# A change to a kernel

A Trainium2 kernel in Tile. Each change is traced through the code before it is run; then its result is given, and at the end why.

## The inputs

From the reference program:

~~~python
D_MODEL = 1024
BATCH = 1
SEQ = 1024
DEPTH = 2
N_MIXERS = 4
DN_ALPHA = (2.0 * DEPTH) ** 0.25
DN_BETA = (8.0 * DEPTH) ** -0.25
LN_EPS = 1e-5
GDN_HEADS = 8
GDN_DK = D_MODEL // GDN_HEADS
GDN_DV = D_MODEL // GDN_HEADS
GDN_CONV = 4
GDN_CHUNK = 64
RET_HEADS = 4
RET_DK = D_MODEL // RET_HEADS
RET_DV = 2 * D_MODEL // RET_HEADS
RET_CHUNK = 128
RET_ROPE_BASE = 10000.0
GMLP_CHUNK = 128
GMLP_WIDTH = 2 * D_MODEL
GMLP_GROUPS = 8
SB_HEADS = 16
SB_DH = D_MODEL // SB_HEADS
SB_BLOCK = 128
FFN_HIDDEN = ((8 * D_MODEL // 3 + 255) // 256) * 256
FFN_CONV = 3
kernel_name = 'hybrid_interleaved_gdn_ret_gmlp_sb_trunk'
F32 = jnp.float32
_drawn_inputs = setup_inputs
def setup_inputs(seed: int = 0) -> dict:
    key = jax.random.key(seed)
    ks = jax.random.split(key, 32)
    D, F = D_MODEL, FFN_HIDDEN
    def nrm(i, shape, scale):
        return jax.random.normal(ks[i], shape, F32) * scale
    gdn_qkv = 2 * GDN_HEADS * GDN_DK + GDN_HEADS * GDN_DV
    gdn_in = gdn_qkv + GDN_HEADS * GDN_DV + 2 * GDN_HEADS
    ret_in = 2 * RET_HEADS * RET_DK + 2 * RET_HEADS * RET_DV
    a_vals = jax.random.uniform(ks[14], (GDN_HEADS,), F32, 1.0, 16.0)
    dt = jnp.exp(jax.random.uniform(ks[15], (GDN_HEADS,), F32, math.log(1e-3), math.log(1e-1)))
    return {
        'x': nrm(0, (BATCH, SEQ, D), 1.0),
        'c': nrm(1, (BATCH, D), 1.0),
        'cond_w': nrm(2, (D, D), D ** -0.5),
        'cond_b': nrm(3, (D,), 0.01),
        'ada_w': nrm(4, (DEPTH, D, 6 * D), 0.1 * D ** -0.5),
        'ada_b': nrm(5, (DEPTH, 6 * D), 0.01),
        'ln_g': 1.0 + nrm(6, (DEPTH, 2, D), 0.02),
        'ln_b': nrm(7, (DEPTH, 2, D), 0.02),
        'ffn_up': nrm(8, (DEPTH, D, 2 * F), D ** -0.5),
        'ffn_conv_w': nrm(9, (DEPTH, FFN_CONV, F), FFN_CONV ** -0.5),
        'ffn_conv_b': nrm(10, (DEPTH, F), 0.01),
        'ffn_down': nrm(11, (DEPTH, F, D), DN_BETA * F ** -0.5),
        'gdn_w_in': nrm(12, (D, gdn_in), D ** -0.5),
        'gdn_conv_w': nrm(13, (GDN_CONV, gdn_qkv), GDN_CONV ** -0.5),
        'gdn_a_log': jnp.log(a_vals),
        'gdn_dt_bias': dt + jnp.log(-jnp.expm1(-dt)),
        'gdn_norm_w': 1.0 + nrm(16, (GDN_DV,), 0.02),
        'gdn_w_out': nrm(17, (GDN_HEADS * GDN_DV, D), DN_BETA * (GDN_HEADS * GDN_DV) ** -0.5),
        'ret_w_in': nrm(18, (D, ret_in), D ** -0.5),
        'ret_w_out': nrm(19, (RET_HEADS * RET_DV, D), DN_BETA * (RET_HEADS * RET_DV) ** -0.5),
        'gmlp_w_in': nrm(20, (D, 2 * GMLP_WIDTH), D ** -0.5),
        'gmlp_ln_g': 1.0 + nrm(21, (GMLP_WIDTH,), 0.02),
        'gmlp_ln_b': nrm(22, (GMLP_WIDTH,), 0.02),
        'gmlp_w_s': nrm(23, (GMLP_GROUPS, GMLP_CHUNK, GMLP_CHUNK), GMLP_CHUNK ** -0.5),
        'gmlp_b_s': 1.0 + nrm(24, (GMLP_GROUPS, GMLP_CHUNK), 0.01),
        'gmlp_w_out': nrm(25, (GMLP_WIDTH, D), DN_BETA * GMLP_WIDTH ** -0.5),
        'sb_w_in': nrm(26, (D, 3 * D), D ** -0.5),
        'sb_w_out': nrm(27, (D, D), DN_BETA * D ** -0.5),
    }
def setup_inputs(seed=0):
    import zlib
    import numpy as np
    out = dict(_drawn_inputs(seed))
    spreads = {}
    factors = {'cond_b': 32.393, 'ada_b': 4.77, 'ffn_conv_b': 8.0, 'gdn_norm_w': 22.961}
    for name, (base, spread) in spreads.items():
        noise = np.random.default_rng([zlib.crc32(name.encode()), seed]).standard_normal(out[name].shape)
        drawn = base * np.exp(spread * noise) if base else spread * noise
        out[name] = __import__('jax').numpy.asarray(drawn.astype(out[name].dtype))
    for name, factor in factors.items():
        out[name] = (out[name] * factor).astype(out[name].dtype)
    return out
~~~

## The kernel

This version passes the check below. Parts that the changes do not touch are left out, as marked.

~~~python
import math
from contextlib import ExitStack, nullcontext
import numpy as np
import concourse.bass as bass
from concourse import mybir
from concourse._compat import with_exitstack
F32 = mybir.dt.float32
F32R = mybir.dt.float32r
AF = mybir.ActivationFunctionType
ALU = mybir.AluOpType
AX = mybir.AxisListType
P = 128
D = 1024
S = 1024
KT = D // P
HALF = 512
NCH = S // P
GH = 8
RH = 4
# ... lines 20 to 23 left out
ALPHA = 4.0 ** 0.25
BAL = {"r11": 0, "r12": 0, "r22": 0, "rS1": 0, "rS2": 0, "rS3": 0, "rS4": 0, "rw21": 0, "rwT1": 0, "rwT2": 0, "rwT3": 0, "rwT4": 0, "rn": 0, "rh": 1, "011": 0, "012": 0, "022": 0, "0S1": 0, "0S2": 0, "0S3": 0, "0S4": 0, "0w21": 0, "0wT1": 0, "0wT2": 0, "0wT3": 0, "0wT4": 0, "0n": 1, "0h": 0, "f11": 0, "f12": 0, "f22": 0, "fS1": 0, "fS2": 0, "fS3": 0, "fS4": 0, "fw21": 0, "fwT1": 0, "fwT2": 0, "fwT3": 0, "fwT4": 0, "fn": 1, "fh": 0, "gw": 99, "gh": 0, "gn": 3, "b1": 0, "b2": 0, "b3": 0, "b4": 0, "bT": 0, "ba": 0, "rw11": 0, "rw22": 0, "0w11": 0, "0w22": 0, "fw11": 0, "fw22": 0}
LN_EPS = 1e-5
@with_exitstack
def trunk_kernel(ctx: ExitStack, tc, A):
    nc = tc.nc
    pe, act, dve, pool, sp = nc.tensor, nc.scalar, nc.vector, nc.gpsimd, nc.sync
    cp = ctx.enter_context(tc.tile_pool(name="cp", bufs=1))
    sb = ctx.enter_context(tc.tile_pool(name="sb", bufs=1))
# ... lines 33 to 39 stand in the diff
        if tag in ("qkv", "auh"):
            return tl(tag, [P, HALF], dt, name), tl(tag, [P, HALF], dt, name)
        t = tl(tag, [P, 2, HALF], dt, name)
        return t[:, 0], t[:, 1]
    def ct(name, shape, dt=F32):
        return cp.tile(shape, dt, tag=name, name=name)
    def acc_tile():
        return ps.tile([P, HALF], F32, tag="acc", name="acc", bufs=4)
    def mm_tile():
        return ps.tile([P, HALF], F32, tag="mm", name="mm", bufs=2)
    def sc_tile():
        return ps.tile([P, HALF], F32, tag="sc", name="sc", bufs=2)
    def acc4():
        return [acc_tile(), acc_tile(), acc_tile(), acc_tile()]
# ... lines 54 to 57 left out
    def v4(ap):
        return ap.rearrange("p (c f) -> p c f", f=P)
    def flat(ap):
        return ap.rearrange("p a b -> p (a b)")
    def hs(half):
        return slice(half * HALF, (half + 1) * HALF)
    xs = [dr.tile([S, D], F32, tag=f"xs{i}", name=f"xs{i}") for i in range(3)]
    oTd = [dr.tile([GH, P, S], F32, tag="oTd0", name="oTd0")]
    def split(dst_h, dst_l, src, eng=dve):
        act.activation(dst_h, src, AF.Copy)
# ... lines 68 to 73 left out
    def load_w(src, tags=("wh", "wl"), raw="wr", eng=dve):
        wr = tl(raw, [P, D])
        anchor["w"] = sp.dma_start(wr, src)
        wh = tl(tags[0], [P, D], F32R, name="wh")
        wl = tl(tags[1], [P, D], F32R, name="wl")
        split(wh, wl, wr, eng)
        return kn(wh), kn(wl)
    def mm3(acc, w, k, hl, first, last, mm=pe.matmul):
        wh, wl = w
        mm(acc, wl[:, k], hl[0], start=first, stop=False)
        mm(acc, wh[:, k], hl[1], start=False, stop=False)
        mm(acc, wh[:, k], hl[0], start=False, stop=last)
    bg, pend = [], []
    bg_ps = [None]
    bg_tag = ["wr"]
    def bg_step(tile=mm_tile):
# ... lines 90 to 92 left out
        while pend and (pend[0][0] <= 0 or not bg):
            pend.pop(0)[1]()
            if not bg:
                break
        if bg:
            nxt = bg.pop(0)()
            if nxt:
                pend.append(list(nxt))
    rowq, rowp = [], []
    def row_step():
        if rowp:
            rowp.pop()()
        if rowq:
            nxt = rowq.pop(0)()
            if nxt:
                rowp.append(nxt[1])
    def gemm_feat(src, hT_, step=True):
        w = load_w(src)
        accs = [acc_tile() for _ in hT_]
# ... lines 112 to 114 left out
        if step:
            bg_step(acc_tile)
        return accs
    cT = ct("cT", [P, KT])
    sp.dma_start(cT, A["cT"])
    dtb = ct("dtb", [P, GH])
    sp.dma_start(dtb, A["gdn_dt_bias"].to_broadcast([P, GH]))
    nea = ct("nea", [P, GH])
    sp.dma_start(nea, A["gdn_a_log"].to_broadcast([P, GH]))
    act.activation(nea, nea, AF.Exp)
# ... lines 125 to 127 left out
    mhalf = ct("mhalf", [P, NCH])
    pool.memset(mhalf, -0.5)
    phalf = ct("phalf", [P, NCH])
    pool.memset(phalf, 0.5)
    def col_sum(a, n, tile):
        pt = tile()
# ... lines 134 to 160 left out
    pt = col_sum(a0, NV, mm_tile)
# ... lines 162 to 177 left out
    def bg_ada(i, j, kind):
        box = {}
        def unit(nh, kp):
            wr = tl(bg_tag[0], [P, 2, HALF], name="mvw")
# ... lines 182 to 220 left out
    def fold(i, which, ln_idx):
# ... lines 222 to 224 left out
        scale = ct(f"fs{i}{which}", [P, KT])
# ... lines 226 to 230 left out
    def build_one(tag, xts, scale, shift, f, eng=dve):
        pt = mm_tile()
# ... lines 233 to 235 left out
        act.activation(tmp, pt, AF.Identity, bias=shift[:, f:f + 1], scale=scale[:, f:f + 1])
# ... lines 237 to 239 left out
    def build_hT(tag, xts, scale, shift, fr=range(KT)):
        return [build_one(tag, xts, scale, shift, f) for f in fr]
    def load_row(src, half, t, key=None, tag="lane"):
# ... lines 243 to 258 left out
    def proj_ln(half, nk, get_hl, wsrc, xsrc, G, key=None, final=None, hooks=(), per=2, tag="lane", done=None):
# ... lines 260 to 267 left out
        def mmt(acc, t, hl, w, kk, first, last):
            sl = slice(t * P, (t + 1) * P)
            wh, wl = w
# ... lines 271 to 274 left out
        for nh in range(2):
            accs = acc4()
            tail = []
# ... lines 278 to 355 left out
    def ln_hooks(half, xts, tag, vecs2, out, dst, key, npool=0):
# ... lines 357 to 360 left out
    def build_T(B, xts, scale, shift, tags):
        tags = dict(zip(("T1", "T2", "T3", "T4", "22"), tags))
        tags["12"] = tags["T1"]
        for nm in tags:
            B[nm] = [None] * 4
        def put(nm, k, src, eng=dve):
# ... lines 367 to 389 left out
        def rest():
            for k in range(4):
                t1, b22 = raw[k]
# ... lines 393 to 404 left out
    norm_w = vcol("norm_w")
# ... lines 406 to 414 left out
        act.activation(oh, acc, AF.Copy, scale=w[:, 3:4])
# ... lines 416 to 419 left out
    feats = {}
    ssq = {}
# ... lines 422 to 424 left out
        for half in range(2):
# ... lines 426 to 441 left out
    first = [None, GH, GH + 1, 0]
# ... lines 443 to 447 left out
    def load_first(n):
        ti = first[n]
# ... lines 450 to 494 left out
    xT = {}
    def turn(half, f):
        pt = mm_tile()
# ... lines 498 to 548 left out
        xT[0, f] = turn(0, f)
# ... lines 550 to 582 left out
    def first_out(n, half, acc):
        ti = first[n]
        if ti is None:
            t = tl("cv", [P, 516], name="ab")
            act.activation(t[0:AB, 0:HALF], acc[0:AB], AF.Copy)
            abh.append(t)
            return
        if half == 0:
            feats[ti] = two("qkv", F32, "qkv")
        prevs[ti] = conv_half(ti, acc, half, feats[ti], prevs.get(ti))
    for half in range(2):
# ... lines 594 to 596 left out
    act.activation(m_lowr, m_low, AF.Copy)
    def c64(name, dt=F32):
        return ct(name, [P, NCH, GH], dt)
    U, DT, R, St = {}, {}, {}, {}
# ... lines 601 to 604 left out
    events = {}
# ... lines 606 to 612 left out
    def pm(out, lhsT, rhs, start=True, stop=True, cost=0.216):
        pq(pe.matmul(out, lhsT, rhs, start=start, stop=stop), cost)
    def ptr(out, src):
        pq(pe.transpose(out, src, ident), 0.109)
    def after_ev(*names):
        return ("ev", names)
    def emit(name, lat=0.0):
        events[name] = clk[0] + lat
    def run(todo):
        pin[0] = None
        live_streams = [[pr, g, 0.0, None] for pr, g in todo]
        while live_streams:
            best = None
            nxt = None
            for s in live_streams:
                if s[3] is not None:
# ... lines 629 to 631 left out
                    elif all(n in events for n in s[3]):
                        s[2], s[3] = max(events[n] for n in s[3]), None
# ... lines 634 to 638 left out
                elif nxt is None or s[2] < nxt:
                    nxt = s[2]
            if best is None:
                assert nxt is not None, [(s[1].__name__, s[1].gi_frame.f_lineno, s[3], free) for s in live_streams]
# ... lines 643 to 647 left out
            elif isinstance(r, list):
                live_streams += [[pr, g, clk[0], None] for pr, g in r]
            elif isinstance(r, tuple):
                best[3] = r[1]
            elif callable(r):
                best[3] = r
            else:
                best[2] = clk[0] + r
    def fx(ti, n):
# ... lines 657 to 663 stand in the diff
        free[tag] -= n
    def give(tag, n):
        free[tag] += n
    g64, beta, sp1, negc = [c64(nm) for nm in ("g64", "beta", "sp1", "negc")]
    gh64, gl64 = c64("gh64", F32R), c64("gl64", F32R)
    eg = ct("eg", [P, 3, NCH, GH])
    egc, edl, egl = eg[:, 0], eg[:, 1], eg[:, 2]
    def gates():
        for q4 in range(2):
            pt = mm_tile()
            for c in range(4):
                pq(pe.transpose(pt[:, c * P:c * P + AB], abh[q4][0:AB, c * P:(c + 1) * P], ident[0:AB, 0:AB]), 0.109)
            pv = v4(pt)
            cs = slice(q4 * 4, (q4 + 1) * 4)
            ab = tl("sm2", [P, 4, 2 * GH], name="ab")
            dve.tensor_copy(ab, pv[:, :, 0:2 * GH])
            dve.tensor_tensor(ab, pv[:, :, 2 * GH:4 * GH], ab, ALU.add)
            dve.tensor_tensor(g64[:, cs], ab[:, :, 0:GH], bm(dtb, 4), ALU.add)
            dve.tensor_copy(beta[:, cs], ab[:, :, GH:2 * GH])
            yield 0.0
        act.activation(beta, beta, AF.Sigmoid)
        dve.tensor_scalar(sp1, g64, -1.0, None, ALU.mult)
        dve.tensor_tensor(sp1, sp1, g64, ALU.min)
        act.activation(sp1, sp1, AF.Exp)
        act.activation(sp1, sp1, AF.Ln, bias=1.0)
        dve.tensor_scalar(g64, g64, 0.0, None, ALU.max)
        dve.tensor_add(g64, g64, sp1)
        dve.tensor_tensor(g64, g64, bm(nea, NCH), ALU.mult)
        dve.tensor_copy(gh64, g64)
        dve.tensor_sub(gl64, g64, gh64)
        emit(("g",), LAT["g1"])
        yield LAT["g1"]
        pt = mm_tile()
        for j, m in enumerate((m_incl, m_low, ones)):
            pm(pt[:, j * 64:(j + 1) * 64], m, flat(g64), cost=0.12)
        act.activation(eg.rearrange("p a c h -> p (a c h)"), pt[:, 0:192], AF.Exp)
        dve.tensor_scalar(negc, egc, -1.0, None, ALU.mult)
    Ld = dr.tile([GH, P, S], F32, tag="Ld", name="Ld")
    mneg = ct("mneg", [P, P])
    dve.tensor_scalar(mneg, m_incl, 1e30, -1e30, ALU.mult, ALU.add)
    def decay(h):
        for q4 in range(2):
            yield from take("t2", 2)
            gm = [tl("t2", [P, 4, P], F32R, name="gm") for _ in range(2)]
# ... lines 708 to 733 stand in the diff
            for q4 in range(2):
                yield LAT["kk"]
                pt = mm_tile()
                for c in range(4):
                    ks = fx(GH + h, q4 * 4 + c)
                    pm(pt[:, c * P:(c + 1) * P], ks, ks)
                for c in range(4):
                    n = q4 * 4 + c
                    junk = tl("S", [P, P], name="jk")
                    dve.scalar_tensor_tensor(junk, pt[:, c * P:(c + 1) * P], 1.0, ident, ALU.mult, ALU.mult,
                                             accum_out=sk[:, n:n + 1])
                qs = q4s(q4)
                dve.tensor_scalar(sk[:, qs], sk[:, qs], 1e-6, None, ALU.add)
                dve.reciprocal(cj[h][:, qs], sk[:, qs])
                dve.tensor_tensor(cj[h][:, qs], cj[h][:, qs], beta[:, qs, h], ALU.mult)
                if q4:
                    pool.tensor_tensor(ir[h], sk, phalf, ALU.pow)
                for c in range(4):
                    n = q4 * 4 + c
# ... lines 753 to 759 stand in the diff
                bs = slice(32 * b, 32 * b + 32)
                act.activation(X[bs, :, hh * 8:hh * 8 + 8].rearrange("p i c -> p c i"), U[h][bs, :, bs], AF.Copy)
        yield from take("lane", 2)
        yield LAT["X"]
        Y = tl("lane", [P, 32, 32], name="Y")
        dve.transpose(flat(Y), flat(X))
        T = tl("lane", [P, 32, 32], name="T")
        pool.memset(T, 0.0)
        pool.memset(flat(T)[:, 0:1024:33], 1.0)
        tmp = tl("fs", [P, 256], name="fs")
        for j in range(31):
            ni, nj = 31 - j, j + 1
            tv = tmp[:, 0:ni * nj].rearrange("p (i j) -> p i j", j=nj)
            dve.tensor_tensor(tv, bc(Y[:, j + 1:, j], nj), bm(T[:, j, 0:nj], ni), ALU.mult)
            ts_ = T[:, j + 1:, 0:nj]
            dve.tensor_tensor(ts_, ts_, tv, ALU.subtract)
            if j % 3 == 2:
                yield LAT["fs"]
        RX = tl("lane", [P, 32, 32], name="RX")
        dve.transpose(flat(RX), flat(T))
        TP = tl("lane", [P, 32, 32], name="TP")
        act.activation(TP, T.rearrange("p i j -> p j i"), AF.Copy)
        TX = tl("lane", [P, 32, 32], name="TX")
# ... lines 783 to 789 stand in the diff
    def dx_(h, n):
# ... lines 791 to 802 stand in the diff
            ch = slice(cx + hh * 8, cx + hh * 8 + 8)
            pool.memset(T0[0:32, hh, :, 32:64], 0.0)
            for b in range(3):
                bs = slice(32 * b, 32 * b + 32)
                cs = slice(32, 64) if b == 1 else slice(0, 32)
                act.activation(T0[bs, hh, :, cs], TX[bs, :, ch].rearrange("p i c -> p c i"), AF.Copy)
        for hh, h in enumerate(heads):
            R[h] = two("auh", F32, "R")
            for q4 in range(2):
                Rv = v4(R[h][q4])
                pool.memset(Rv, 0.0)
                ch = slice(cx + hh * 8 + q4 * 4, cx + hh * 8 + q4 * 4 + 4)
                for b in range(4):
                    bs = slice(32 * b, 32 * b + 32)
                    src = RX[bs, :, ch].rearrange("p i c -> p c i")
                    if b < 2:
# ... lines 819 to 826 stand in the diff
        xa = tl("t2", [P, HALF], name="xa")
        for o in (0, 64):
            l3, h3 = slice(o, o + 32), slice(o + 32, o + 64)
            for hh, h in enumerate(heads):
                for n in range(NCH):
                    c0 = hh * 256 + 32 * n
                    pm(pa[h3, c0:c0 + 32], U[h][l3, n, h3], T0[l3, hh, n, 0:32], cost=0.028)
        for o in (0, 64):
            act.activation(xa[o + 32:o + 64], pa[o + 32:o + 64], AF.Copy)
        yield LAT["t1"]
        pb = mm_tile()
        for o in (0, 64):
            l3, h3 = slice(o, o + 32), slice(o + 32, o + 64)
            for hh, h in enumerate(heads):
                for n in range(NCH):
                    c0 = hh * 256 + 32 * n
                    pm(pb[l3, c0:c0 + 32], xa[h3, c0:c0 + 32], rx(h, n)[h3, h3], cost=0.028)
                    if o == 0:
                        pm(pb[h3, c0:c0 + 32], rx(h, n)[h3, h3], xa[h3, c0:c0 + 32], cost=0.028)
        for hh, h in enumerate(heads):
            pv = pb[:, hh * 256:hh * 256 + 256].rearrange("p (c f) -> p c f", f=32)
            dve.tensor_scalar(T0[32:64, hh, :, 0:32], pv[32:64], -1.0, None, ALU.mult)
            for o in (64, 0):
                l3, h3 = slice(o, o + 32), slice(o + 32, o + 64)
                for q4 in range(2):
                    dve.tensor_scalar(v4(R[h][q4])[l3, :, h3], pv[l3, q4s(q4)], -1.0, None, ALU.mult)
        give("t2", 1)
        yield LAT["t2"]
        yield from take("t2", 2)
        xb = {}
        for hh, h in enumerate(heads):
            pa = mm_tile()
            xb[h] = tl("t2", [P, HALF], name="xb")
            for n in range(NCH):
                pm(pa[hi, 64 * n:64 * n + 64], U[h][lo, n, hi], T0[lo, hh, n], cost=0.056)
            act.activation(xb[h][hi], pa[hi], AF.Copy)
        emit(("Ufree", p))
        give("lane", 1)
        yield LAT["t3"]
        for h in heads:
            pb = mm_tile()
            for n in range(NCH):
                pm(pb[lo, 64 * n:64 * n + 64], xb[h][hi, 64 * n:64 * n + 64], rx(h, n)[hi, hi], cost=0.056)
            pv = pb.rearrange("p (c f) -> p c f", f=64)
            for q4 in range(2):
                dve.tensor_scalar(v4(R[h][q4])[lo, :, hi], pv[lo, q4s(q4)], -1.0, None, ALU.mult)
        give("t2", 2)
# ... lines 874 to 883 stand in the diff
                yield LAT["mm"]
        emit(("v", p))
# ... lines 886 to 892 stand in the diff
                yield LAT["mm"]
# ... lines 894 to 916 stand in the diff
            dve.tensor_tensor(t, t, pt, ALU.mult)
            emit(("D", h, q4), LAT["D"])
            yield LAT["mm"]
# ... lines 920 to 950 stand in the diff
                    dve.scalar_tensor_tensor(Sn, S0, egl[:, n, h:h + 1], p5, ALU.mult, ALU.add)
                S0 = Sn
            if n % 4 == 0:
                yield after_ev(("D", h, n // 4))
            pm(p3, dx_(h, n), w)
            if n == 0:
                act.activation(vn, p3, AF.Copy)
            else:
                dve.tensor_add(vn, vn, p3)
            if n == 3 or n == NCH - 1:
                give("auh", 1)
# ... lines 962 to 971 stand in the diff
        so = tl("sm2", [P, 4], name="so")
        act.activation(d, o, AF.Square)
        dve.tensor_reduce(so, d, AX.X, ALU.add)
        dve.scalar_tensor_tensor(so, so, 1.0 / P, ssq[h][:, qs], ALU.mult, ALU.add)
# ... lines 976 to 1023 stand in the diff
                for half in range(2):
                    sp.dma_start(feats[ti][half], qd[ti, :, hs(half)])
                emit(("f", ti), LAT["ld"])
                continue
            if kind == "h":
                if ti > 1:
                    acc = acc_tile()
                    for k in range(KT):
# ... lines 1032 to 1037 stand in the diff
                    emit(("f", first[ti]), LAT["fv"])
                continue
            w = load_w(A["gdn_wz" if kind == "z" else "gdn_wqkv"][ti])
            prev = None
            if kind != "z":
                feats[ti] = []
            if kind == "s":
                yield from take("xT", 1)
                away.append(ti)
                oq = two("xT", F32, "oq")
            for half in range(2):
                if kind == "c":
                    yield from take("qkv", 1)
                acc = acc_tile()
                for k in range(KT):
                    mm3(acc, w, k, hT[half][k], k == 0, k == KT - 1, pm)
                    yield 0.0
                if kind != "z":
                    feats[ti].append(tl("qkv", [P, HALF], name="qkv") if kind == "c" else oq[half])
                    prev = conv_half(ti, acc, half, feats[ti], prev)
                    if kind == "s":
                        act.dma_start(qd[ti, :, hs(half)], feats[ti][half])
                else:
                    cv = tl("cv", [P, 516], name="sg")
                    act.activation(cv[:, 0:HALF], acc, AF.Silu)
                    act.dma_start(zd[ti, :, hs(half)], cv[:, 0:HALF])
            if kind != "z":
                if ti < GH:
                    yield [(0.2, ssq_late(ti))]
                elif kind == "s":
                    give("xT", 1)
# ... lines 1069 to 1090 stand in the diff
        raws = []
        for k in range(n):
            gs = []
            if k in early:
                g = tl("aux", [P, S], name="zg")
                sp.dma_start(g, zd[k])
                gs = [g[:, hs(hf)] for hf in range(2)]
                bg_step()
            else:
                accs = gemm_feat(units[k], hT)
                for hf in range(2):
                    cv = tl("cv", [P, 516], name="sg")[:, 0:HALF]
                    act.activation(cv, accs[hf], AF.Silu)
                    gs.append(cv)
            raw = held.get(k) or two(tags[k], F32, "raw")
            for hf in range(2):
                if k not in held:
                    anchor["x", mixer] = sp.dma_start(raw[hf], oTd[mixer][k][:, hs(hf)])
                dve.tensor_tensor(raw[hf], raw[hf], gs[hf], ALU.mult)
            raws.append(raw)
        return raws
    def out_hl(raws):
        done = {}
        def get(half, k):
            hl = done.pop((half, k), None)
            if hl is None:
                hl = two("hTb", F32R, "hl")
                split(hl[0], hl[1], raws[k][half])
                if len(raws) == GH:
# ... lines 1120 to 1122 left out
    def c_of(q, a, b):
        if b is None:
            return a
        dve.tensor_tensor(b, a, b, ALU.add)
        return b
    def strassen(hT0, xts, scale, shift, items, tags=("hTb", "hTb", "qkv", "qkv", "aux"), direct=False, late=()):
# ... lines 1129 to 1133 left out
        held = {}
        def side(n, s):
            out = []
            for u in items[n][:2]:
                w = held.pop(u.offset, None) or load_w(u)
                if n == 0 and s == 0:
                    held[u.offset] = w
                X = acc_tile()
                for i, b in enumerate((("11", "21"), ("12", "22"))[s]):
                    for k in range(4):
                        mm3(X, w, k + 4 * i, B[b][k], i == 0 and k == 0, i == 1 and k == 3)
                out.append(X)
            return out
        ahead, sinks = {}, {}
        for n in (1, 0):
            X = side(n, 0)
            if direct:
                sinks[n] = items[n][2]()
                for i in range(2):
                    sinks[n](2 * i, X[i], None)
                continue
            if n:
                t = tl("xT", [P, 2, HALF], name="ah")
                ahead[n] = [t[:, 0], t[:, 1]]
            else:
                ahead[n] = [tl("cv", [P, 516], name="ah")[:, 0:HALF] for _ in range(2)]
            for t, x in zip(ahead[n], X):
                act.activation(t, x, AF.Copy)
        rest = build_T(B, xts, scale, shift, tags)
        def block(src):
            n = nblk[0]
            nblk[0] += 1
            t = tl(("wh", "wl")[n % 2], [P, 2, HALF], F32R, name="wb")
            split(t[:, 0], t[:, 1], src)
            return kn(t[:, 0]), kn(t[:, 1])
        def prod(src, b, onto=None):
            w = block(src)
            if onto is None:
                nacc[0] += 1
                acc = (acc_tile, acc_tile, sc_tile)[nacc[0] % 3]()
# ... lines 1174 to 1178 left out
        def psub(x, y, op=ALU.subtract):
            t = mm_tile()
            dve.tensor_tensor(t, x, y, op)
            return t
        def drain(n):
            for _ in range(min(n, len(late))):
                late.pop(0)()
        def wino(n, sink):
# ... lines 1187 to 1196 left out
            X = prod(a11, "11")
            p1 = copy_of(X)
            s1 = psub(a21, a22, ALU.add)
            sink(0, prod(a12, "21"), p1)
            s2 = psub(s1, a11)
# ... lines 1202 to 1207 left out
            s3 = psub(a11, a21)
# ... lines 1209 to 1224 left out
        for n in range(2):
# ... lines 1226 to 1230 left out
            X = side(n, 1)
# ... lines 1232 to 1256 left out
    def proj_gen(nj, ablk, wsrc, slots, xsrc, G, final, ln_next, tag, ltags, dst, key, mm=pe.matmul, gate=None):
        bal = {nm: BAL[ltags[4] + nm] for nm in ABLK + ("w11", "w21", "w22", "wT1", "wT2", "wT3", "wT4", "n", "h")}
        pa = [tl("aux", [P, 2, HALF], name="pa") for _ in range(4)]
        p1 = [pa[t // 2][:, t % 2] for t in range(4)]
        p5 = [pa[2 + t // 2][:, t % 2] for t in range(4)]
        u2 = []
        box = {}
        C, X, R = {}, {}, {}
# ... lines 1265 to 1402 left out
        for st in steps[:ahead]:
            load_b(*st)
        hooks = []
        for p, (an, bn, fin, side, fresh) in enumerate(prods):
# ... lines 1407 to 1412 left out
            tail = []
# ... lines 1414 to 1472 left out
    def layer_tail(i, mix, wout, xsrc, x_mid, x_out, ln_next, final):
        sc2, sh2 = fold(i, 1, 2 * i)
        if i == 0:
            bg_ada(0, 5, "row")
            bg_tag[0] = "xT"
# ... lines 1478 to 1486 left out
            bg_tag[0] = "wr"
# ... lines 1488 to 1490 left out
        bg_gain(2 * i, x_mid, xg[i + 1], "xT")
# ... lines 1492 to 1499 left out
        up = A["ffn_up"][i]
        late = []
        def pair_items(fp):
            g, o = [], {}
            def gate_start():
                g.extend(tl("lane", [P, D], name="g") for _ in range(2))
                def gate(q, a, b):
                    dst = g[q // 2][:, hs(q % 2)]
                    if b is None:
                        act.activation(dst, a, AF.Copy)
                    else:
                        dve.tensor_tensor(dst, a, b, ALU.add)
                return gate
            def conv_q(q):
# ... lines 1514 to 1516 left out
                t = tl("qkv", [P, HALF], name="o")
                act.activation(t, gv[:, hs(hf)], AF.Copy, scale=w[:, 2:3])
                for j in (1, 2):
# ... lines 1520 to 1522 left out
                    dve.scalar_tensor_tensor(tv, gv[:, c0 - j:c1 - j], w[:, 2 - j:3 - j], tv, ALU.mult, ALU.add)
# ... lines 1524 to 1531 left out
            def store(nm, q):
                sp.dma_start(ad[fp, ABLK.index(nm)], o[q])
            def up_start():
                seen = []
                def gated(q, a, b):
                    while q not in o:
                        late.pop(0)()
                    c = a
                    if b is not None:
                        dve.tensor_tensor(c, a, b, ALU.add)
# ... lines 1542 to 1545 left out
                    if len(seen) == 4:
                        for d, x, y, op, nm in ((1, 1, 3, ALU.add, "S1"), (0, 1, 0, ALU.subtract, "S2"),
                                                (2, 2, 0, ALU.subtract, "S4"), (3, 3, 0, ALU.subtract, "S3")):
                            def one(d=d, x=x, y=y, op=op, nm=nm):
                                (dve if fp == 0 else pool).tensor_tensor(o[d], o[x], o[y], op)
                                store(nm, d)
# ... lines 1552 to 1558 left out
        while rowq or rowp:
            row_step()
        slots = {"c": "hTa", "x": "qkv"}
        gb2 = gain_rows(3, ("mid", i), "hTb") if final else None
        return proj_st(proj_gen(NF // 2, ablk_of(ad, "qkv"), A["ffn_down"][i], slots, xg[i + 1], rows[i, 5],
                       (gb2, x_out) if final else None, ln_next, "hTb", ("hTb", "hTa", 8, 6, "f") if final else ("qkv", "hTa", 8, 4, "0"), x_out, ("out", i)))
    g1 = two("auh", F32, "g1")
    for nh in range(2):
        pt = mm_tile()
        for c in range(4):
            dg = tl("S", [P, P], name="dg")
            dve.tensor_scalar(dg, ident, vecs[0, 2][:, nh * 4 + c:nh * 4 + c + 1], None, ALU.mult)
# ... lines 1571 to 1577 stand in the diff
            while bg or pend:
                bg_step()
            fbox["f"] = fold(1, 0, 1)
        return fbox["f"]
    h0, xts = layer_tail(0, raws, A["gdn_wout"], xin, xs[0], xs[1], next0, False)
    dmask = tl("lane", [P, RH * P], name="dm")
    with after(("out", 0)):
        pool.dma_start(dmask, A["dm"])
    zeta = vcol("zeta")
    gamma_c = [float(np.exp(np.float32(P) * np.log(np.float32(1.0) - np.float32(2.0) ** np.float32(-5.0 - h))))
               for h in range(RH)]
    cs = {}
    def trig(h, j):
        key = j or ("q", h)
        if key not in cs:
            cs[key] = [two("auh", F32, "trig") for _ in range(2)]
            for i, t in enumerate(cs[key]):
                for hf in range(2):
                    sp.dma_start(t[hf], (A["trig"][i] if j else A["trigq"][h, i])[:, hs(hf)])
        return cs[key]
    qd = dr.tile([2, RH, 2, P, S], F32, tag="qd", name="qd")
    gd = dr.tile([16, P, S], F32, tag="gd", name="gd")
    od = dr.tile([8, 7, P, HALF], F32, tag="od", name="od")
    def rope_item(h, j):
        def start():
            c = {}
            def sink(q, a, b):
# ... lines 1605 to 1610 left out
                m = tl("lane", [P, 2, HALF], name="rm")
# ... lines 1612 to 1617 left out
                for d, x in enumerate((x1, x2)):
                    act.dma_start(qd[j, h, d][:, hs(hf)], x)
            return sink
        u = 8 * j + 2 * h
        return A["ret_wqk"][u], A["ret_wqk"][u + 1], start, None
    def gate_item(u):
        def start():
            def sink(q, a, b):
                c = c_of(q, a, b) if b is not None else tl("cv", [P, 516], name="sg")[:, 0:HALF]
                act.activation(c, a if b is None else c, AF.Silu)
                act.dma_start(gd[u + q // 2][:, hs(q % 2)], c)
            return sink
        return A["ret_wg"][u], A["ret_wg"][u + 1], start, None
# ... lines 1631 to 1633 left out
    mixed = [(ropes if q == "r" else gates_).pop(0) for q in "rrgrgrrgrgrrgg"]
    B = strassen(h0, xts, sc_r, sh_r, [gate_item(0), gate_item(2)] + mixed, ("hTa", "aux", "qkv", "qkv", "hTa"), True)
    hT = [h0, []]
    xlo = []
    for t in range(4):
        x = tl("cv", [P, 516], name="xlo")[:, 0:HALF]
        r0 = HALF + t * P
        with after(("out", 0)):
            sp.dma_start(x, xs[1][r0:r0 + P, 0:HALF])
        xlo.append(x)
    hT[1] = build_hT("hTa", xlo, sc_r, sh_r, range(4)) + B["22"]
    def ret_v(h, half):
        accs = acc4()
        for kp in range(4):
            wh, wl = load_w(A["ret_wv"][h, kp])
            for kk in range(2):
                kt = kp * 2 + kk
                hl = hT[half][kt]
                ns = slice(kk * 4, kk * 4 + 4)
                for t in range(4):
                    ts_ = slice(t * P, (t + 1) * P)
                    pm(accs[t], hl[1][:, ts_], wh[:, ns], start=(kt == 0), stop=False)
                    pm(accs[t], hl[0][:, ts_], wl[:, ns], start=False, stop=False)
                    pm(accs[t], hl[0][:, ts_], wh[:, ns], start=False, stop=(kt == KT - 1))
                    yield 0.0
            bg_step()
        for t in range(4):
            yield from take("qkv", 2)
            vv = two("qkv", F32R, "vv")
            split(vv[0], vv[1], accs[t])
            va[h].append(vv)
        emit(("rv", h, half), RL["v"])
    def ret_front(h, n, q, k):
# ... lines 1667 to 1669 left out
        pk = mm_tile()
        p1 = pk[:, 2 * P:3 * P]
        for j in range(2):
            pm(p1, kh[j][:, s4], qh[j][:, s4], start=(j == 0), stop=(j == 1))
# ... lines 1674 to 1685 left out
    def core(h):
# ... lines 1687 to 1694 left out
        for n in range(NCH):
# ... lines 1696 to 1698 left out
            Sn = None
            if n < NCH - 1:
                kz = r["kz"]
                Sn = tl("lane", [P, 2, HALF], name="Sr")
                for j in range(2):
                    js = slice(j * P, (j + 1) * P)
                    p2 = sc_tile()
# ... lines 1706 to 1715 left out
            po = sc_tile()
# ... lines 1717 to 1728 left out
    def ret_back(h, n, po):
        st = tl("st", [P, 2, 6], name="rst")
# ... lines 1731 to 1735 left out
        on = tl("t2", [P, HALF], name="on")
# ... lines 1737 to 1741 left out
        pt = mm_tile()
        for j in range(4):
            ptr(pt[:, j * P:(j + 1) * P], on[:, j * P:(j + 1) * P])
        ot = tl("cv", [P, 516], name="ot")[:, 0:HALF]
# ... lines 1746 to 1759 left out
        for a, nm in enumerate(("11", "12")):
            sp.dma_start(pv[:, a], blk(nm))
        act.dma_start(blk("22"), ov[:, 1])
        for d, x, y, op, nm in ((ov[:, 0], ov[:, 0], ov[:, 1], ALU.add, "S1"), (pv[:, 0], ov[:, 0], pv[:, 0], ALU.subtract, "S2"),
                                (pv[:, 1], pv[:, 1], pv[:, 0], ALU.subtract, "S4"), (ov[:, 1], ov[:, 1], pv[:, 0], ALU.subtract, "S3")):
# ... lines 1765 to 1782 left out
        slots = {"c": "hTb", "x": "hTb"}
# ... lines 1784 to 1869 left out
def kernel(**inputs):
# ... lines 1871 to 1874 left out
    arrays, A = {}, {}
    for name, a in _layout({k: np.asarray(v) for k, v in inputs.items()}).items():
        a = np.ascontiguousarray(a)
        arrays[f"in_{name}"] = a
        A[name] = nc.dram_tensor(f"in_{name}", a.shape, mybir.dt.from_np(a.dtype), kind="ExternalInput").ap()
    A["out"] = nc.dram_tensor("out_0_dram", (S, D), F32, kind="ExternalOutput").ap()
# ... lines 1881 to 1884 left out
~~~

## The check

Each version is built for the chip and then run in the instruction-level simulator with its race detector on. The run must end, and the outputs must be finite and agree with the reference within bounds. A version can fail by a data race, a semaphore race, a deadlock, NaN or inf, wrong values, a read of memory that it has not written, or a refusal by the build. The simulator fills memory that was never written with NaN and refuses most reads of bytes that still belong to an earlier tile. Tile gives a tile its slot at its first write; tiles of one tag take their slots in the order in which the code first writes them, while other ready work may be reordered; a deadlock over slots is found when the kernel is built.

## Change 1, to the kernel above

~~~diff
--- before.py
+++ after.py
@@ -33,7 +33,7 @@
     ps = ctx.enter_context(tc.tile_pool(name="ps", bufs=4, space=bass.MemoryType.PSUM))
     dr = ctx.enter_context(tc.tile_pool(name="dr", bufs=1, space=bass.MemoryType.DRAM))
     BUFS = {"hTa": 8, "hTb": 8, "qkv": 20, "aux": 4, "auh": 8, "lane": 4, "cv": 4, "ada": 1,
-            "wr": 2, "wh": 2, "wl": 2, "t2": 3, "sm": 14, "sm2": 6, "st": 8, "s8": 6, "S": 4, "qx": 3, "fs": 1, "xT": 2}
+            "wr": 2, "wh": 2, "wl": 2, "t2": 3, "sm": 14, "sm2": 6, "st": 8, "s8": 6, "S": 6, "qx": 3, "fs": 1, "xT": 2}
     def tl(tag, shape, dt=F32, name=None):
         return sb.tile(shape, dt, tag=tag, name=name or tag, bufs=BUFS[tag])
     def two(tag, dt=F32, name=None):
@@ -657,7 +657,7 @@
         return feats[ti][n // 4][:, n % 4 * P:(n % 4 + 1) * P]
     def q4s(q4):
         return slice(q4 * 4, (q4 + 1) * 4)
-    free = {"qkv": 20 - 2 * (len(first) - 1), "lane": 4, "aux": 4, "auh": 8, "t2": 3, "xT": 2}
+    free = {"qkv": 20 - 2 * (len(first) - 1), "lane": 4, "aux": 0, "auh": 8, "t2": 3, "xT": 2}
     def take(tag, n):
         while free[tag] < n:
             yield lambda: free[tag] >= n
@@ -708,26 +708,29 @@
             for t, g in zip(gm, (gh64, gl64)):
                 pool.tensor_tensor(t, bm(m_incl, 4), bc(g[:, q4s(q4), h], P), ALU.mult)
             yield LAT["gm"]
-            pt = mm_tile()
+            pt = acc_tile() if h > 3 else sc_tile()
             pm(pt, m_lowr, gm[1], start=True, stop=False)
             pm(pt, m_lowr, gm[0], start=False, stop=True)
             dve.tensor_tensor(U[h][:, q4s(q4)], v4(pt), bm(mneg, 4), ALU.add)
             give("t2", 2)
-    def uhome(h):
-        return "xT" if h in (4, 5) else "aux"
-    def t_decay(h):
-        yield after_ev(("g",), ("DD", h - 1), ("M", h // 4 - 1))
-        yield from take(uhome(h), 1)
-        U[h] = tl(uhome(h), [P, NCH, P], name="U")
-        yield from decay(h)
-        act.activation(flat(U[h]), flat(U[h]), AF.Exp)
-        sp.dma_start(Ld[h], flat(U[h]))
-        emit(("DD", h))
+    def t_decay(p):
+        yield after_ev(("g",), ("DD", p - 1), ("T", p // 2 - 1))
+        for h in pairs[p]:
+            yield from take("aux", 1)
+            U[h] = tl("aux", [P, NCH, P], name="U")
+            yield from decay(h)
+        yield LAT["mm"]
+        for h in pairs[p]:
+            act.activation(flat(U[h]), flat(U[h]), AF.Exp)
+            sp.dma_start(Ld[h], flat(U[h]))
+        emit(("DD", p), LAT["exp"])
     def t_path(g):
-        heads = pairs[2 * g] + pairs[2 * g + 1]
+        heads = quads[g]
         X = None
+        if g:
+            yield after_ev(*[("Sh", h) for h in quads[g - 1]])
         for hh, h in enumerate(heads):
-            yield after_ev(("f", GH + h), ("DD", h))
+            yield after_ev(("f", GH + h), ("DD", h // 2))
             sk = tl("sm", [P, NCH], name="sk")
             cj[h] = tl("sm", [P, NCH], name="cj")
             ir[h] = tl("sm", [P, NCH], name="ir")
@@ -753,7 +756,6 @@
                     dve.scalar_tensor_tensor(U[h][:, n], pt[:, c * P:(c + 1) * P], cj[h][:, n:n + 1],
                                              U[h][:, n], ALU.mult, ALU.mult)
             if X is None:
-                yield after_ev(("T0", 2 * g - 1))
                 yield from take("lane", 1)
                 X = tl("lane", [P, 32, 32], name="X")
             for b in range(4):
@@ -783,7 +785,6 @@
         dve.transpose(flat(TX), flat(TP))
         RTX[g] = (RX, TX)
         give("lane", 1)
-        emit(("Tq", g))
         emit(("T", g), LAT["T"])
     def rx(h, n):
         return R[h][n // 4][:, n % 4 * P:n % 4 * P + P]
@@ -791,12 +792,11 @@
         return DT[h, n // 4][:, n % 4 * P:n % 4 * P + P]
     def t_chain(p):
         heads = pairs[p]
-        yield after_ev(("T", p // 2), ("Dt", p - 1))
+        yield after_ev(("T", p // 2))
         RX, TX = RTX[p // 2]
         cx = p % 2 * 16
         yield from take("auh", 4)
         yield from take("lane", 1)
-        emit(("T0", p))
         T0 = tl("lane", [P, 2, NCH, 64], name="T0")
         lo, hi = slice(0, 64), slice(64, 128)
         for hh, h in enumerate(heads):
@@ -819,8 +819,9 @@
                         act.activation(Rv[bs, :, bs], src, AF.Copy)
                     else:
                         pool.tensor_copy(Rv[bs, :, bs], src)
-        if cx:
+        if ("T0", p ^ 1) in events:
             give("lane", 2)
+        emit(("T0", p))
         yield LAT["T0"]
         yield from take("t2", 1)
         pa = mm_tile()
@@ -874,10 +875,10 @@
         emit(("R", p), LAT["mm"])
     def prep(p):
         heads = pairs[p]
-        yield after_ev(("Tq", p // 2), *[("f", 2 * GH + h) for h in heads])
+        yield after_ev(("T", p // 2), *[("f", 2 * GH + h) for h in heads])
         for q4 in range(2):
             for h in heads:
-                pt = mm_tile()
+                pt = acc_tile()
                 for c in range(4):
                     ptr(pt[:, c * P:(c + 1) * P], fx(2 * GH + h, q4 * 4 + c))
                 dve.tensor_tensor(v4(feats[2 * GH + h][q4]), v4(pt), bc(ir[h][:, q4s(q4)], P), ALU.mult)
@@ -886,7 +887,7 @@
         yield after_ev(("Ufree", p))
         for h in heads:
             for q4 in range(2):
-                pt = mm_tile()
+                pt = acc_tile()
                 for c in range(4):
                     ptr(pt[:, c * P:(c + 1) * P], fx(GH + h, q4 * 4 + c))
                 dve.tensor_tensor(U[h][:, q4s(q4)], v4(pt), bc(edl[:, q4s(q4), h], P), ALU.mult)
@@ -894,23 +895,17 @@
         emit(("kd", p))
     def dt_half(p, q4):
         heads = pairs[p]
-        if q4 == 0:
-            yield after_ev(("Tq", p // 2), ("M", p - 1))
-            yield from take("lane", 1)
-            t = tl("lane", [P, 2, HALF], name="DT")
-            tiles = [t[:, 0], t[:, 1]]
-        else:
-            yield after_ev(("Tq", p // 2), ("S", p - 1))
-            yield from take("auh", 2)
-            emit(("Dt", p))
-            tiles = [tl("auh", [P, HALF], name="DT") for _ in range(2)]
+        home = ("lane", "xT")[q4]
+        yield after_ev(*((("R", p),) if q4 else (("T0", p | 1), ("T0", p & 2))))
+        yield from take(home, 1)
+        tiles = two(home, F32, "DT")
         for h, t in zip(heads, tiles):
             DT[h, q4] = t
             sp.dma_start(t, Ld[h][:, hs(q4)])
         yield LAT["ld"]
         for h, t in zip(heads, tiles):
             yield after_ev(("f", h))
-            pt = mm_tile()
+            pt = acc_tile()
             for c in range(4):
                 n = q4 * 4 + c
                 pm(pt[:, c * P:(c + 1) * P], fx(GH + h, n), fx(h, n))
@@ -920,31 +915,36 @@
     def vrx(h, n):
         return fx(2 * GH + h, n)
     def scan(p, h):
-        yield after_ev(("R", p), ("v", p), ("kd", p), ("Sh", h - 2))
+        yield after_ev(("R", p & 2), ("R", p), ("v", p), ("kd", p))
+        home = "qx"
+        if p % 2:
+            home = "t2"
+            if h == pairs[p][0]:
+                yield from take("t2", 3)
+                emit(("Sn", p))
+            yield after_ev(("Sn", p))
         S0 = None
         for n in range(NCH):
-            pc, po = sc_tile(), acc_tile()
-            p1, p2, p5 = [pc[:, i * P:(i + 1) * P] for i in range(3)]
-            p3, p4 = [po[:, i * P:(i + 1) * P] for i in range(2)]
+            pc = mm_tile() if p % 2 else sc_tile()
+            p1, p2, p5, p4 = [pc[:, i * P:(i + 1) * P] for i in range(4)]
+            p3 = p1
             vn = vrx(h, n)
-            if n == 0:
-                u = vn
-            else:
+            if n:
                 pm(p1, fx(GH + h, n), S0)
                 if n == 1:
                     yield after_ev(("f", h))
                 pm(p4, fx(h, n), S0)
-                u = tl("S", [P, P], name="u")
-                dve.scalar_tensor_tensor(u, p1, negc[:, n, h:h + 1], vn, ALU.mult, ALU.add)
-                act.activation(vn, p4, AF.Copy, scale=egc[:, n, h:h + 1])
+                dve.scalar_tensor_tensor(vn, p1, negc[:, n, h:h + 1], vn, ALU.mult, ALU.add)
                 yield LAT["s1"]
-            pm(p2, rx(h, n), u)
+            pm(p2, rx(h, n), vn)
             w = tl("S", [P, P], name="w")
             act.activation(w, p2, AF.Copy, scale=cj[h][:, n:n + 1])
+            if n:
+                act.activation(vn, p4, AF.Copy, scale=egc[:, n, h:h + 1])
             yield LAT["s2"]
             if n < NCH - 1:
                 pm(p5, U[h][:, n], w)
-                Sn = tl("qx", [P, P], name="Sn")
+                Sn = tl(home, [P, P], name="Sn")
                 if n == 0:
                     dve.tensor_copy(Sn, p5)
                 else:
@@ -962,10 +962,11 @@
                 yield [(0.5, tail(p, h, n // 4))]
             if n < NCH - 1:
                 yield LAT["s3"]
-        give(uhome(h), 1)
+        give("aux", 1)
         emit(("Sh", h))
-        if all(("Sh", g) in events for g in pairs[p]):
-            emit(("S", p))
+        if p % 2 and all(("Sh", g) in events for g in pairs[p]):
+            give("lane", 2)
+            give("t2", 3)
     def tail(p, h, q4):
         qs = q4s(q4)
         o, d = v4(feats[2 * GH + h][q4]), v4(DT[h, q4])
@@ -976,48 +977,39 @@
         pool.tensor_tensor(so, so, mhalf[:, 0:4], ALU.pow)
         dve.tensor_tensor(o, o, bc(so, P), ALU.mult)
         yield LAT["tail"]
-        pt = mm_tile()
+        pt = acc_tile()
         for c in range(4):
             ptr(pt[:, c * P:(c + 1) * P], o[:, c])
-        if p < 3:
-            act.activation(d, v4(pt), AF.Copy, scale=norm_w)
-            act.dma_start(oTd[0][h, :, hs(q4)], flat(d))
-        else:
-            if h not in kept:
-                yield from take("aux", 1)
-                kept[h] = two("aux", F32, "ot")
-            act.activation(kept[h][q4], pt, AF.Copy, scale=norm_w)
-        give("qkv", 3)
+        act.activation(d, v4(pt), AF.Copy, scale=norm_w)
+        act.dma_start(oTd[0][h, :, hs(q4)], flat(d))
+        give("qkv", 2 if p % 2 else 3)
         emit(("tail", h, q4))
-        if q4 == 1:
-            give("auh", 1)
-        elif all(("tail", g, 0) in events for g in pairs[p]):
-            give("lane", 1)
-            emit(("M", p))
+        if all(("tail", g, q4) in events for g in pairs[p]):
+            give(("lane", "xT")[q4], 1)
     bg_ada(0, 4, "col")
     bg_ada(0, 3, "col")
     bg_ada(0, 2, "col")
-    kept = {}
     zd = dr.tile([GH, P, S], F32, tag="zd", name="zd")
     def ssq_late(ti):
         yield LAT["ssq"]
         ssq_tile(ti, ptr)
         if ti in away:
             give("xT", 1)
+            emit(("st", ti))
         else:
             emit(("f", ti), 1.0)
     qd = dr.tile([3 * GH, P, S], F32, tag="qd", name="qd")
     away = []
-    def filler(items, zs, qs):
-        items = list(items)
-        while items or zs:
-            short = not items or (items[0][0] == "c" and free["qkv"] < 2)
-            if short and qs and items and free["xT"]:
-                kind, ti = "s", qs.pop(0)
-            elif short and zs:
-                kind, ti = "z", zs.pop(0)
-            else:
-                kind, ti = items.pop(0)
+    def load_q(p):
+        for h in pairs[p]:
+            yield after_ev(("st", h), ("T0", p), ("T0", p - 1))
+            yield from take("lane", 1)
+            feats[h] = two("lane", F32, "q")
+            for half in range(2):
+                sp.dma_start(feats[h][half], qd[h, :, hs(half)])
+            emit(("f", h), LAT["ld"])
+    def filler(items):
+        for kind, ti in items:
             if kind == "c" and ti in away:
                 yield from take("qkv", 2)
                 feats[ti] = two("qkv", F32, "qkv")
@@ -1032,6 +1024,7 @@
                         mm3(acc, ws[ti], k, hT[1][k], k == 0, k == KT - 1, pm)
                         yield 0.0
                     first_out(ti, 1, acc)
+                    give("aux", 2)
                 if first[ti] < GH:
                     yield [(0.2, ssq_late(first[ti]))]
                 else:
@@ -1069,22 +1062,22 @@
                 else:
                     emit(("f", ti), LAT["fv"])
             bg_step(acc_tile)
-    LAT = {"kk": 3.05, "ld": 1.14, "g1": 17.30, "gm": 2.50, "mm": 1.81, "T": 4.98, "X": 3.38, "fs": 4.4, "T0": 5.00, "t1": 1.65, "t2": 2.35, "t3": 1.34, "D": 2.67, "s1": 1.60, "s2": 1.22, "s3": 1.26, "tail": 12.31, "ssq": 9.30, "fv": 2.85}
+    LAT = {"kk": 3.6, "exp": 3.2, "ld": 6.0, "g1": 12.0, "gm": 3.0, "mm": 2.2, "T": 6.0, "X": 3.4, "fs": 4.85, "T0": 5.5, "t1": 2.0, "t2": 3.3, "t3": 1.7, "D": 2.7, "s1": 1.9, "s2": 1.4, "s3": 1.8, "tail": 12.5, "ssq": 9.3, "fv": 4.0}
+    events["T", -1] = events["DD", -1] = 0.0
     pairs = [(2 * p, 2 * p + 1) for p in range(GH // 2)]
-    for nm in ("S", "T0", "Dt", "M"):
-        events[nm, -1] = 0.0
-    events["Sh", -1] = events["Sh", -2] = 0.0
     c, z = "c", "z"
     K, V = GH, 2 * GH
-    items = [("h", 1), ("h", 2), (c, K + 2), (c, K + 3), ("h", 3), (c, V), (c, V + 1), (c, 1), (c, V + 2), (c, V + 3),
-             (c, 2), (c, 3), (c, K + 4), (c, K + 5), (c, K + 6), (c, K + 7),
-             (c, V + 4), (c, V + 5), (c, 4), (c, 5), (c, V + 6), (c, V + 7), (c, 6), (c, 7)]
-    events["DD", -1] = 0.0
-    todo = [(-1.0, gates()), (9.0, filler(items, list(range(GH)), [2, 3, K + 4, K + 5, K + 6, K + 7]))] + [(h // 2 + 0.28, t_decay(h)) for h in range(GH)]
+    s = "s"
+    quads = [tuple(range(4)), tuple(range(4, 8))]
+    items = [("h", 1), ("h", 2), ("h", 3), (c, K + 2), (c, K + 3), (z, 0), (c, V), (c, V + 1), (c, V + 2), (c, V + 3), (c, 1),
+             (s, 2), (s, 3), (s, K + 4), (s, K + 5), (s, K + 6), (z, 1), (z, 2), (c, K + 4), (c, K + 5), (c, K + 6),
+             (c, K + 7), (s, 6), (s, 7), (c, V + 4), (c, V + 5), (c, V + 6), (c, V + 7), (c, 4), (c, 5),
+             (z, 3), (z, 4), (z, 5), (z, 6), (z, 7)]
+    todo = [(-1.0, gates()), (9.0, filler(items)), (0.3, t_path(0)), (2.3, t_path(1)), (0.9, load_q(1)), (2.9, load_q(3))]
     for p in range(4):
-        todo += [(p + 0.2, t_chain(p)), (p + 0.25, prep(p)), (p + 0.22, dt_half(p, 0)), (p + 0.24, dt_half(p, 1)),
-                 (p + 0.0, scan(p, pairs[p][0])), (p + 0.05, scan(p, pairs[p][1]))]
-    todo += [(2 * g + 0.3, t_path(g)) for g in range(2)]
+        q = p & 2
+        todo += [(q + 0.28, t_decay(p)), (q + 0.2, t_chain(p)), (q + 0.25, prep(p)), (q + 0.22, dt_half(p, 0)), (q + 0.24, dt_half(p, 1)),
+                 (q + 0.0 + p % 2 * 0.1, scan(p, pairs[p][0])), (q + 0.05 + p % 2 * 0.1, scan(p, pairs[p][1]))]
     run(todo)
     zearly = list(range(GH))
     def gate_phase(units, mixer, n, tags, early=(), held={}):
@@ -1571,7 +1564,7 @@
             pe.matmul(pt[:, c * P:(c + 1) * P], ones, dg, start=True, stop=True)
         act.activation(g1[nh], pt, AF.Copy)
     rows[0, 2] = g1
-    raws = gate_phase(A["gdn_wz"], 0, GH, ["qkv"] * GH, zearly, kept)
+    raws = gate_phase(A["gdn_wz"], 0, GH, ["qkv"] * GH, zearly)
     fbox = {}
     def next0():
         if not fbox:
~~~

### Trace

1. Hunks in order.
   - `BUFS["S"]` goes 4 to 6 (512 B each).
   - `free["aux"]` goes 4 to 0.
   - `decay` takes its bank from acc or sc. `t_decay` works per pair, and U lives always in aux.
   - `t_path` uses `quads`, waits for `("Sh", h)` of the previous quad and drops the `T0` and `Tq` events.
   - `t_chain` drops `Dt`, and its lane give depends on the partner.
   - `prep`, `kd`, `dt_half` and `tail` use acc banks. DT homes are lane and xT.
   - `scan` uses one bank per step, `u` is folded into `vn`, and Sn sits in qx or t2.
   - `tail` drops `kept` and changes its gives.
   - `load_q` is new, and `filler` walks a fixed list and gives aux.
   - LAT, the event seeds, `items`, `todo` and the `gate_phase` call change.

2. Names first. `DD,-1` and `T,-1` are seeded, and `t_decay` asks `("T", p // 2 - 1)`: -1, -1, 0, 0. `t_path` asks `("DD", h // 2)`, which is emitted per pair. `Tq`, `Dt`, `M`, `S` have no printed reader left. `LAT["exp"]` exists in the new table. `quads` and `pairs` are set before `run(todo)`. `st` is emitted only for `away` heads, and `load_q` asks for 2, 3, 6, 7, all of which are `(s, …)` items. Every waited event has an emitter in the printed text.

3. aux tokens start at 0. `give("aux", 2)` lies under `if ti > 1`, so h 2 and h 3 give 4 in total, equal to `"aux": 4`. `t_decay(0)` and `(1)` take one per head: 4. Heads 4 to 7 take what `scan` returns with `give("aux", 1)`. U is [P, 8, 128] fp32, 4 KiB, as a [P, S] aux tile is. The count balances.

4. qkv: 20 - 2*3 = 14 free, slots for 8, 9 and 0 already held. Items K+2, K+3, V to V+3 and 1 take 7*2 = 14, leaving 0; the next ones are `s` and `z`, which need none. Tails return 4*3 = 12 for pair 0 and 4*2 = 8 for pair 1, since pair 1's q lies in lane. The second half takes K+4..K+7 (8), V+4..V+7 (8), 4 and 5 (4) = 20. No token is lost.

5. lane, 4 tokens. `t_path` takes X, then Y and T (3); RX follows dead X, TP dead Y, TX dead T; one is given, leaving RX and TX. Two chains take T0: 4. The chain that finds its partner's `T0` gives 2. Could both or neither give? The test precedes `emit(("T0", p))` with no yield between, so exactly the second gives. Then each T0 returns one after `Ufree`. Demand afterwards is DT(0,0), DT(1,0) and q 2, q 3: 4. `scan` on odd p gives 2 for q, `tail` gives one per pair. `t_path(1)` waits for all four `Sh`, and the remaining DT tokens come from tails that need no lane.

6. xT, 2 tokens: `dt_half(p,1)` after `("R", p)`, and each `s` item. Could DT(0,1) and DT(1,1) hold both while q 2 still needs `s`? Pair 0 needs only K, V, 0 and 1 features, all earlier in `items` than `(s, 2)`, so its tails run and return one. In the second half `(s, 6)`, `(s, 7)` precede V+4, which scan 2 needs; both DT tiles taking xT first would block. `R,2` needs `T,1`, which needs `("f", K+7)`, the 31-step solve and a chain. The filler reaches `(s, 6)` right after K+7. By `LAT["fs"]` alone the solve yields ten times 4.85, about 48; the 48 matmuls per half at 0.216 come to about 21 per `s` item. `s` should get its token first. It is a matter of the model's clock, so a small risk remains.

7. t2, 3 tokens. Odd `scan` takes all 3 after `R` of both chains of its quad, so no chain of that quad needs t2 any more. `t_decay(2)` may wait for it; scan 1 needs `load_q`, `dt_half`, none of which uses t2. Holding and waiting do not cross. Sn for two heads in 3 slots: S0_A, S0_B, Sn_A; the `scalar_tensor_tensor` that writes Sn_A is S0_A's last read, so Sn_B takes that slot. The same count serves qx on even p, since scan 2 starts only after quad 0's `Sh`.

8. auh: two chains take 4 each, 8 in all; `give("auh", 1)` at n 3 and 7 of two heads returns 4 per pair. DT no longer sits there.

9. Scan by hand, one 2 KiB bank: p1 0-127, p2 128-255, p5 256-383, p4 384-511, p3 = p1. n = 0: p2 from vn, w, p5, Sn copied, p3, vn = p3. This overwrites vn after PE has read it, a WAR that Tile tracks. n = 1: p1, p4, `vn` = p1*negc + vn, p2, w, then `act.activation(vn, p4…)`, p5, p3 into p1's columns after VectorE read them, add. Does `start=True` on p2 spoil p4? The Trainium skill says such a matmul clears only the written-bits of the bank, not data, and nothing accumulates here. n = 7 skips p5. Every region is written whole before its read. Each VectorE instruction has one PSUM tensor input (p1, p5, p3).

10. Same-bank access: ACT reads p4 while PE may write p5. The Trainium skill's PSUM page makes a collision of two engines on one bank an error; Tile orders same-bank pairs within a tensor, and pc is one tile.

11. PSUM slots: acc 4, mm 2, sc 2. At n == 1 both odd heads hold the mm banks while awaiting `f`. That comes from qd, a DMA load and acc work. If unseen `ssq_tile` uses mm, its bank waits for pc. Even heads hold sc; `decay` uses sc only for h <= 3, whose `DD` precedes R0. Clear, unless `ssq_tile` uses mm.

12. `load_q`: `two("lane")` gives two [P, 512] views that `fx` slices. `ssq_late` reads the old `feats[h]` before `emit(("st", ti))`, and the load follows. The qd read after write is a tracked DRAM dependency.

13. `kept` is gone: pair 3 now goes to `oTd[0]`, and `gate_phase` with default `held={}` loads all 8, 16 of 20 qkv tiles; z items cover 0 to 7. Whether the omitted `layer_tail` lines need over 4 more qkv slots is not printed. `S` adds 1 KiB; the total cannot be formed.

14. No fault follows from the printed lines. The riskiest access is p3 reusing p1's columns in a single bank, closed by the read of p1 preceding p2, w and p3 in data order; second is xT order at `(s, 6)`. The forecast is a pass.

Verdict before the run: it passes the check (chance of passing: 82 in 100).

### Result

The version passed the check. It also gave the right result on a Trainium2 chip.

## Why change 1 passed

A near version deadlocked:

~~~text
DeadlockException: Deadlock detected!
Tile gm_3210 (needed by I-3212, InstTensorTensor from kernel.py::709) is waiting for a slot of tag 't2' of pool 'sb' (bufs=3); all of that tag's slots are held by Sn_3076, Sn_3079, gm_3209.
Tile wh_3455 (needed by I-3457, InstActivation from kernel.py::67) is waiting for a slot of tag 'wh' (without tag= or offset=, a tile's tag is its name) of pool 'sb' (bufs=2); all of that tag's slots are held by wh_3032, wh_3292.
Tile R_4629 (needed by I-4631, InstMemset from kernel.py::813) is waiting for a slot of tag 'auh' of pool 'sb' (bufs=8); all of that tag's slots are held by R_2113, R_2125, R_4584, R_4585, R_4596, R_4597, R_4617, R_4618.
[cut]
~~~

From that version to this one:

~~~diff
--- before.py
+++ after.py
@@ -917,5 +917,11 @@
     def scan(p, h):
         yield after_ev(("R", p & 2), ("R", p), ("v", p), ("kd", p))
-        home = "t2" if p % 2 else "qx"
+        home = "qx"
+        if p % 2:
+            home = "t2"
+            if h == pairs[p][0]:
+                yield from take("t2", 3)
+                emit(("Sn", p))
+            yield after_ev(("Sn", p))
         S0 = None
         for n in range(NCH):
@@ -961,4 +967,5 @@
         if p % 2 and all(("Sh", g) in events for g in pairs[p]):
             give("lane", 2)
+            give("t2", 3)
     def tail(p, h, q4):
         qs = q4s(q4)
~~~

It could most easily have broken in tag `t2`, which has 3 slots. In odd pairs the scans' `Sn` tiles move there from `qx`, while `decay` for the next quad writes two `gm` tiles in the same tag.

`yield from take("t2", 3)` in the first head's scan, with `emit(("Sn", p))` and `yield after_ev(("Sn", p))` for both heads, reserves the whole tag. `give("t2", 3)` returns it once both heads have emitted `Sh`. Meanwhile `decay` stops at its own `yield from take("t2", 2)`.

The near version chose `t2` without taking tokens, so `decay`'s take could succeed beside live states. Its message shows that: `Sn_3076`, `Sn_3079` and `gm_3209` hold the slots, and `gm_3210` waits. Likely each `Sn` needs a successor before it is free, because the `scalar_tensor_tensor` that writes the next `Sn` reads it as `S0`. That successor comes after `gm_3210` in slot order. `give("t2", 2)` is bookkeeping and frees no slot. The `wh` and `R` waits are likely consequences.

The deciding rule comes from the stated slot order and the code. The earlier kernel was protected by `Sn = tl("qx", [P, P], name="Sn")`.

The trace in hindsight. Step 7 decided it: it read the `take("t2", 3)` reservation and showed that two heads' states fit 3 slots. Step 14 ranked other places as riskiest, but the near version broke at the tag of step 7.

Step 6 is false in "48 matmuls per half" and "about 21 per `s` item". `mm3` issues 3 matmuls for each of 8 `k`, so 24 per half and 48 per item, about 10.4 at 0.216. The smaller cost strengthens its conclusion.

Step 11 rested on the left-out `ssq_tile`, and step 13 on left-out `layer_tail` lines. The pass settles both doubts, and the xT doubt of step 6, for the simulator. The chip run gave the right result too.

To carry over. When a change moves a tile that lives across loop steps into a tag shared with another interleaved stream, check that it takes that tag's tokens for its whole life and returns them after the last holder. Count the slots at the moment when the other stream asks for several.
